# Layer-norm token statistics accumulated in PSUM across the last output tiles, and a broadcast-operand matmul for the normalisation rows

A Trainium2 kernel in Tile, reviewed for correctness before it was run.

## The reference

~~~python
import jax, jax.numpy as jnp
from jax import lax
import numpy as np
D_MODEL = 2048
BATCH = 1
SEQ = 256
DEPTH = 2
GRID_W = 64
HEAD_DIM = 128
NA_HEADS = 4
NA_WIN_ROWS = 8
NA_WIN_COLS = 16
MLA_HEADS = 6
MLA_Q_RANK = 512
MLA_KV_RANK = 256
MLA_NOPE = 128
MLA_ROPE = 64
MLA_V = 128
MLA_Q_BLOCK = 128
ROPE_THETA = 10000.0
SWA_HEADS = 6
SWA_KV_HEADS = 2
SWA_WINDOW = 128
SWA_BLOCK = 128
D_A = NA_HEADS * HEAD_DIM
D_B = MLA_HEADS * MLA_V
D_C = SWA_HEADS * HEAD_DIM
D_MIX = D_A + D_B + D_C
IN_A = 3 * D_A
IN_B = MLA_Q_RANK + MLA_KV_RANK + MLA_ROPE
IN_C = (SWA_HEADS + 2 * SWA_KV_HEADS) * HEAD_DIM
D_IN = IN_A + IN_B + IN_C
D_FF = -(-8 * D_MODEL // (3 * 256)) * 256
DEEPNORM_ALPHA = (2 * DEPTH) ** 0.25
DEEPNORM_BETA = (8 * DEPTH) ** -0.25
LN_EPS = 1e-5
RMS_EPS = 1e-6
NEG_INF = -1e30
kernel_name = "hybrid_parallel_heads_encoder"
def layer_norm(x, g, b):
    xf = x.astype(jnp.float32)
    mu = xf.mean(-1, keepdims=True)
    var = jnp.square(xf - mu).mean(-1, keepdims=True)
    return ((xf - mu) * lax.rsqrt(var + LN_EPS) * g.astype(jnp.float32) + b.astype(jnp.float32)).astype(x.dtype)
def rms_norm(x, g):
    xf = x.astype(jnp.float32)
    ms = jnp.square(xf).mean(-1, keepdims=True)
    return (xf * lax.rsqrt(ms + RMS_EPS) * g.astype(jnp.float32)).astype(x.dtype)
def rope(x, pos):
    half = x.shape[-1] // 2
    inv = ROPE_THETA ** (-jnp.arange(half, dtype=jnp.float32) / half)
    ang = pos.astype(jnp.float32)[:, None] * inv[None, :]
    cos = jnp.cos(ang)[:, None, :]
    sin = jnp.sin(ang)[:, None, :]
    x1 = x[..., :half].astype(jnp.float32)
    x2 = x[..., half:].astype(jnp.float32)
    return jnp.concatenate([x1 * cos - x2 * sin, x2 * cos + x1 * sin], axis=-1).astype(x.dtype)
def neighbourhood_attention(q, k, v, rpb):
    B, S, H, d = q.shape
    rows = S // GRID_W
    kh = min(NA_WIN_ROWS, rows)
    r = jnp.arange(rows)
    r0 = jnp.clip(r - kh // 2, 0, rows - kh)
    row_idx = r0[:, None] + jnp.arange(kh)[None, :]
    col = jnp.arange(GRID_W)
    c0 = jnp.clip(col - NA_WIN_COLS // 2, 0, GRID_W - NA_WIN_COLS)
    col_in = (col[None, :] >= c0[:, None]) & (col[None, :] < c0[:, None] + NA_WIN_COLS)
    qg = q.reshape(B, rows, GRID_W, H, d)
    kg = k.reshape(B, rows, GRID_W, H, d)[:, row_idx]
    vg = v.reshape(B, rows, GRID_W, H, d)[:, row_idx]
    s = jnp.einsum('brqhd,brkwhd->bhrqkw', qg, kg).astype(jnp.float32) * (d ** -0.5)
    roff = row_idx - r[:, None] + (NA_WIN_ROWS - 1)
    coff = jnp.clip(col[None, :] - col[:, None], -(NA_WIN_COLS - 1), NA_WIN_COLS - 1) + (NA_WIN_COLS - 1)
    bias = rpb.astype(jnp.float32)[:, roff[:, None, :, None], coff[None, :, None, :]]
    s = jnp.where(col_in[None, None, None, :, None, :], s + bias[None], NEG_INF)
    p = jax.nn.softmax(s.reshape(B, H, rows, GRID_W, kh * GRID_W), axis=-1)
    p = p.reshape(B, H, rows, GRID_W, kh, GRID_W).astype(v.dtype)
    o = jnp.einsum('bhrqkw,brkwhd->brqhd', p, vg)
    return o.reshape(B, S, H * d)
def latent_attention(c_q, c_kv, k_rope, q_norm_g, kv_norm_g, w_uq, w_ukv, pos):
    B, S, _ = c_q.shape
    H = MLA_HEADS
    q = (rms_norm(c_q, q_norm_g) @ w_uq).reshape(B, S, H, MLA_NOPE + MLA_ROPE)
    q_nope = q[..., :MLA_NOPE]
    q_pe = rope(q[..., MLA_NOPE:], pos)
    kv = (rms_norm(c_kv, kv_norm_g) @ w_ukv).reshape(B, S, H, MLA_NOPE + MLA_V)
    k_nope = kv[..., :MLA_NOPE]
    v = kv[..., MLA_NOPE:]
    k_pe = rope(k_rope[:, :, None, :], pos)[:, :, 0]
    scale = (MLA_NOPE + MLA_ROPE) ** -0.5
    nb = S // MLA_Q_BLOCK
    qn_blocks = q_nope.reshape(B, nb, MLA_Q_BLOCK, H, MLA_NOPE).transpose(1, 0, 2, 3, 4)
    qp_blocks = q_pe.reshape(B, nb, MLA_Q_BLOCK, H, MLA_ROPE).transpose(1, 0, 2, 3, 4)
    def one_block(blk):
        qn, qp = blk
        s = jnp.einsum('bqhd,bkhd->bhqk', qn, k_nope) + jnp.einsum('bqhr,bkr->bhqk', qp, k_pe)
        p = jax.nn.softmax(s.astype(jnp.float32) * scale, axis=-1).astype(v.dtype)
        return jnp.einsum('bhqk,bkhd->bqhd', p, v)
    o = lax.map(one_block, (qn_blocks, qp_blocks))
    return o.transpose(1, 0, 2, 3, 4).reshape(B, S, H * MLA_V)
def windowed_gqa(q, k, v, sink):
    B, S, H, d = q.shape
    hkv = k.shape[2]
    G = H // hkv
    T = SWA_BLOCK
    nb = S // T
    qb = q.reshape(B, nb, T, hkv, G, d)
    def band(x):
        xp = jnp.pad(x.reshape(B, nb, T, hkv, d), ((0, 0), (1, 1), (0, 0), (0, 0), (0, 0)))
        return jnp.concatenate([xp[:, :-2], xp[:, 1:-1], xp[:, 2:]], axis=2)
    kb = band(k)
    vb = band(v)
    s = jnp.einsum('bnqhgd,bnshd->bhgnqs', qb, kb).astype(jnp.float32) * (d ** -0.5)
    blk = jnp.arange(nb)[:, None]
    qpos = blk * T + jnp.arange(T)[None, :]
    kpos = (blk - 1) * T + jnp.arange(3 * T)[None, :]
    dist = jnp.abs(qpos[:, :, None] - kpos[:, None, :])
    valid = (dist <= SWA_WINDOW) & (kpos[:, None, :] >= 0) & (kpos[:, None, :] < S)
    slopes = jnp.asarray(np.array([2.0 ** (-8.0 * (i + 1) / H) for i in range(H)], dtype=np.float32))
    s = s - slopes.reshape(hkv, G)[None, :, :, None, None, None] * dist.astype(jnp.float32)[None, None, None]
    s = jnp.where(valid[None, None, None], s, NEG_INF)
    sink_l = jnp.broadcast_to(sink.astype(jnp.float32).reshape(1, hkv, G, 1, 1, 1), s.shape[:-1] + (1,))
    p = jax.nn.softmax(jnp.concatenate([s, sink_l], axis=-1), axis=-1)[..., :-1].astype(v.dtype)
    o = jnp.einsum('bhgnqs,bnshd->bnqhgd', p, vb)
    return o.reshape(B, S, H * d)
def setup_inputs(seed: int = 0) -> dict:
    key = jax.random.key(seed)
    ks = jax.random.split(key, 20)
    L, D = DEPTH, D_MODEL
    nrm = jax.random.normal
    beta = DEEPNORM_BETA
    col_scale = np.ones((D_IN,), dtype=np.float32)
    col_scale[2 * D_A:3 * D_A] = beta
    v_c0 = IN_A + IN_B + (SWA_HEADS + SWA_KV_HEADS) * HEAD_DIM
    col_scale[v_c0:v_c0 + SWA_KV_HEADS * HEAD_DIM] = beta
    ukv_scale = np.ones((MLA_HEADS, MLA_NOPE + MLA_V), dtype=np.float32)
    ukv_scale[:, MLA_NOPE:] = beta
    ukv_scale = ukv_scale.reshape(-1)
    return {
        "x": nrm(ks[0], (BATCH, SEQ, D), jnp.float32),
        "c": nrm(ks[1], (BATCH, D), jnp.float32),
        "w_ada": nrm(ks[2], (L, D, 6 * D), jnp.float32) * (0.1 * D ** -0.5),
        "b_ada": nrm(ks[3], (L, 6 * D), jnp.float32) * 0.01,
        "w_in": nrm(ks[4], (L, D, D_IN), jnp.float32) * (D ** -0.5) * jnp.asarray(col_scale),
        "na_rpb": nrm(ks[5], (L, NA_HEADS, 2 * NA_WIN_ROWS - 1, 2 * NA_WIN_COLS - 1), jnp.float32) * 0.1,
        "mla_q_norm": 1.0 + 0.02 * nrm(ks[6], (L, MLA_Q_RANK), jnp.float32),
        "mla_kv_norm": 1.0 + 0.02 * nrm(ks[7], (L, MLA_KV_RANK), jnp.float32),
        "mla_w_uq": nrm(ks[8], (L, MLA_Q_RANK, MLA_HEADS * (MLA_NOPE + MLA_ROPE)), jnp.float32) * (MLA_Q_RANK ** -0.5),
        "mla_w_ukv": nrm(ks[9], (L, MLA_KV_RANK, MLA_HEADS * (MLA_NOPE + MLA_V)), jnp.float32) * (MLA_KV_RANK ** -0.5) * jnp.asarray(ukv_scale),
        "swa_sink": nrm(ks[10], (L, SWA_HEADS), jnp.float32) * 0.5,
        "out_norm_g": 1.0 + 0.02 * nrm(ks[11], (L, D_MIX), jnp.float32),
        "w_o": nrm(ks[12], (L, D_MIX, D), jnp.float32) * (D_MIX ** -0.5) * beta,
        "ln1_g": 1.0 + 0.02 * nrm(ks[13], (L, D), jnp.float32),
        "ln1_b": 0.02 * nrm(ks[14], (L, D), jnp.float32),
        "w_gu": nrm(ks[15], (L, D, 2 * D_FF), jnp.float32) * (D ** -0.5),
        "w_down": nrm(ks[16], (L, D_FF, D), jnp.float32) * (D_FF ** -0.5) * beta,
        "ln2_g": 1.0 + 0.02 * nrm(ks[17], (L, D), jnp.float32),
        "ln2_b": 0.02 * nrm(ks[18], (L, D), jnp.float32),
    }
def reference(x, c, w_ada, b_ada, w_in, na_rpb, mla_q_norm, mla_kv_norm, mla_w_uq, mla_w_ukv,
              swa_sink, out_norm_g, w_o, ln1_g, ln1_b, w_gu, w_down, ln2_g, ln2_b):
    B, S, D = x.shape
    pos = jnp.arange(S, dtype=jnp.int32)
    cond = jax.nn.silu(c)
    for l in range(DEPTH):
        mod = cond @ w_ada[l] + b_ada[l]
        sh1, sc1, g1, sh2, sc2, g2 = [m[:, None, :] for m in jnp.split(mod, 6, axis=-1)]
        u = x * (1.0 + sc1) + sh1
        proj = u @ w_in[l]
        pa = proj[..., :IN_A]
        pb = proj[..., IN_A:IN_A + IN_B]
        pc = proj[..., IN_A + IN_B:]
        qa = pa[..., :D_A].reshape(B, S, NA_HEADS, HEAD_DIM)
        ka = pa[..., D_A:2 * D_A].reshape(B, S, NA_HEADS, HEAD_DIM)
        va = pa[..., 2 * D_A:].reshape(B, S, NA_HEADS, HEAD_DIM)
        ya = neighbourhood_attention(qa, ka, va, na_rpb[l])
        cq = pb[..., :MLA_Q_RANK]
        ckv = pb[..., MLA_Q_RANK:MLA_Q_RANK + MLA_KV_RANK]
        kr = pb[..., MLA_Q_RANK + MLA_KV_RANK:]
        yb = latent_attention(cq, ckv, kr, mla_q_norm[l], mla_kv_norm[l], mla_w_uq[l], mla_w_ukv[l], pos)
        dq = SWA_HEADS * HEAD_DIM
        dk = SWA_KV_HEADS * HEAD_DIM
        qc = pc[..., :dq].reshape(B, S, SWA_HEADS, HEAD_DIM)
        kc = pc[..., dq:dq + dk].reshape(B, S, SWA_KV_HEADS, HEAD_DIM)
        vc = pc[..., dq + dk:].reshape(B, S, SWA_KV_HEADS, HEAD_DIM)
        yc = windowed_gqa(qc, kc, vc, swa_sink[l])
        gn = out_norm_g[l]
        y = jnp.concatenate([rms_norm(ya, gn[:D_A]),
                             rms_norm(yb, gn[D_A:D_A + D_B]),
                             rms_norm(yc, gn[D_A + D_B:])], axis=-1)
        x = layer_norm(DEEPNORM_ALPHA * x + (1.0 + g1) * (y @ w_o[l]), ln1_g[l], ln1_b[l])
        u = x * (1.0 + sc2) + sh2
        gu = u @ w_gu[l]
        h = jax.nn.silu(gu[..., :D_FF]) * gu[..., D_FF:]
        x = layer_norm(DEEPNORM_ALPHA * x + (1.0 + g2) * (h @ w_down[l]), ln2_g[l], ln2_b[l])
    return x
_drawn_inputs = setup_inputs
def setup_inputs(seed=0):
    import zlib
    import numpy as np
    out = dict(_drawn_inputs(seed))
    spreads = {}
    factors = {'na_rpb': 3.061,
     'mla_q_norm': 8.0,
     'mla_kv_norm': 6.67,
     'swa_sink': 8.0,
     'out_norm_g': 5.299}
    for name, (base, spread) in spreads.items():
        noise = np.random.default_rng([zlib.crc32(name.encode()), seed]).standard_normal(out[name].shape)
        drawn = base * np.exp(spread * noise) if base else spread * noise
        out[name] = __import__('jax').numpy.asarray(drawn.astype(out[name].dtype))
    for name, factor in factors.items():
        out[name] = (out[name] * factor).astype(out[name].dtype)
    return out
~~~

## The kernel before

This version passed the check below.

Parts that the change does not touch are left out, as marked.

~~~python
import math
from contextlib import ExitStack
import numpy as np
import concourse.bass as bass
import concourse.tile as tile
from concourse import mybir
from concourse._compat import with_exitstack
F32 = mybir.dt.float32
F32R = mybir.dt.float32r
AF = mybir.ActivationFunctionType
ALU = mybir.AluOpType
AX = mybir.AxisListType
PSUM = bass.MemoryType.PSUM
P = 128
D = 2048
S = 256
L = 2
KT = D // P
GRID_W = 64
WIN_COLS = 16
A_HEADS = 4
B_HEADS = 6
C_HEADS = 6
C_KV = 2
ROPE = 64
D_FF = 5632
NFF = D_FF // P
FFG = 4
GSZ = NFF // FFG
ALPHA = (2 * L) ** 0.25
LN_EPS = 1e-5
RMS_EPS = 1e-6
BIG = 1e30
SC_AC = 128 ** -0.5
SC_B = 192 ** -0.5
NVEC = 96 + 64 + 4 + 2 + 16
HK = KT // 2
HB, KO = 6, 12
KS, NS = 11, 12
HO, KC = 7, 10
RES = (0, 1, 2, 3, 4, 5, 6, 7, 20, 21, 16, 17, 18, 19)
ROT = (22, 14, 15, 8, 9, 10, 11, 12, 13)
# ... lines 43 to 66 left out
DEFER = 8
RATE = ((0.19, 0.135, 0.135), (0.04, 0.05, 0.05))
NPOOL = 4
V_ADA, V_LN1G, V_LN1B, V_LN2G, V_LN2B = 0, 96, 112, 128, 144
V_QN, V_KVN, V_GN = 160, 164, 166
C_ID, C_FOLD, C_CS, C_MASK, C_ONES, C_DIST = 0, 128, 256, 512, 576, 704
NCONST = 1088
SLOPES = [float(np.float32(2.0 ** (-8.0 * (i + 1) / C_HEADS))) for i in range(C_HEADS)]
@with_exitstack
def tile_encoder(ctx: ExitStack, tc: tile.TileContext, xT, cB, w_ada, vecs, rpb, sink, consts,
# ... lines 77 to 79 left out
    cst = ctx.enter_context(tc.tile_pool(name="cst", bufs=1))
    wp = ctx.enter_context(tc.tile_pool(name="wp", bufs=1))
    sb = ctx.enter_context(tc.tile_pool(name="sb", bufs=1))
    ps = ctx.enter_context(tc.tile_pool(name="ps", bufs=1, space=PSUM))
    def t2k(name):
        return sb.tile([P, 512], F32, tag="t2k", bufs=T2K, name=name)
    def t2kr(name):
        return sb.tile([P, 512], F32R, tag="t2k", bufs=T2K, name=name)
    def t1k(name):
        return sb.tile([P, S], F32, tag="t1k", bufs=T1K, name=name)
    def tmp(name, tag="tmp", bufs=6):
        return sb.tile([P, S], F32, tag=tag, bufs=bufs, name=name)
    def small(name, n=2):
        return sb.tile([P, n], F32, tag="small", bufs=24, name=name)
    def pg(name):
        return ps.tile([P, 512], F32, tag="g", bufs=4, name=name)
    def pa(tag, bufs, name):
        return ps.tile([P, 512], F32, tag=tag, bufs=bufs, name=name)
    cs = cst.tile([P, NCONST], F32, name="cs")
# ... lines 99 to 104 left out
    cond = cst.tile([P, D], F32, name="cond")
    crow = wp.tile([P, D], F32, tag="raw", bufs=RAWB, name="crow")
    sy.dma_start(out=crow[:1], in_=cB)
    vec = cst.tile([P, L * NVEC], F32, name="vec")
    sy.dma_start(out=vec, in_=vecs)
    snk = cst.tile([P, L * C_HEADS], F32, name="snk")
    nsnk = cst.tile([P, L * C_HEADS], F32, name="nsnk")
# ... lines 112 to 121 left out
    eps_ln = cst.tile([P, 1], F32, name="eps_ln")
    ve.memset(eps_ln, LN_EPS / (ALPHA * ALPHA))
    warm = cst.tile([P, 1], F32, name="warm")
    eps_rms = cst.tile([P, 1], F32, name="eps_rms")
    ve.memset(eps_rms, RMS_EPS)
    ax = cst.tile([P, KT, S], F32, name="ax")
# ... lines 128 to 130 left out
    for l in range(L):
        for part in range(6):
            mods[l, part] = cst.tile([P, KT], F32, name=f"mod{l}_{part}")
# ... lines 134 to 148 left out
    def ada(n):
        for _ in range(n):
# ... lines 151 to 153 left out
            w = wp.tile([P, D], F32, tag="raw", bufs=RAWB, name=f"ada{l}_{part}_{k}")
            sy.dma_start(out=w, in_=w_ada[l, part * KT + k])
            with after(gate[0]), tc.high_priority(100 if l == 0 and part < 2 else -1000):
                ve.tensor_tensor_reduce(out=w, in0=w, in1=cond, op0=ALU.mult, op1=ALU.add, scale=1.0,
                                        scalar=vcol(l, V_ADA + part * KT + k), accum_out=mods[l, part][:, k:k + 1])
            g = ada_group(l, part)
# ... lines 160 to 172 left out
    uid = [0]
    def raw_ins(i):
        return i.ins if hasattr(i, "ins") else i
    def after(*ins):
        st = ExitStack()
        for i in ins:
            if i is not None:
                st.enter_context(tc.issue_after(i))
        return st
    def wload(src, cols, splits, gates=(), lo_eng=None):
        uid[0] += 1
        u = uid[0]
        pace(5.2 * cols / 2048)
        raw = wp.tile([P, 2048], F32, tag="raw", bufs=RAWB, name=f"raw{u}")
# ... lines 187 to 189 left out
        for i, n in enumerate(splits):
            hi = wp.tile([P, 1024], F32R, tag="hi", bufs=HIB, name=f"hi{u}_{i}")
            lo = wp.tile([P, 1024], F32R, tag="lo", bufs=HIB, name=f"lo{u}_{i}")
            eng = lo_eng[i] if lo_eng else ve
            with after(*gates):
                ac.activation(out=hi[:, :n], in_=raw[:, c0:c0 + n], func=AF.Copy)
                eng.tensor_tensor(out=lo[:, :n], in0=raw[:, c0:c0 + n], in1=hi[:, :n].bitcast(F32), op=ALU.subtract)
            res.append((c0, n, hi, lo))
            c0 += n
        def get(c, n):
            for s0, m, hi, lo in res:
                if s0 <= c and c + n <= s0 + m:
                    return hi[:, c - s0:c - s0 + n], lo[:, c - s0:c - s0 + n]
            raise AssertionError
        return get
    def gemm_t(acc, get, c0, X, kts):
        n = len(kts)
        for run in (range(n),):
            for i in run:
                pe.matmul(acc[:], lhsT=get(c0 + i * P, P)[0], rhs=X[kts[i]][:], start=(i == 0), stop=False)
            for i in run:
                last_mm[0] = raw_ins(pe.matmul(acc[:, :S], lhsT=get(c0 + i * P, P)[1], rhs=X[kts[i]][:, :S],
                                               start=False, stop=(i == n - 1)))
    def gemm_last(acc, get, X, kts):
        ops = []
        for i, k in enumerate(kts):
            h, lo = get(i * P, P)
            ops += [(h, X[k][:, :S]), (h, X[k][:, S:]), (lo, X[k][:, :S])]
        for i, (w, x) in enumerate(ops):
            m_ = pe.matmul(acc[:, :S], lhsT=w, rhs=x, start=(i == 0), stop=(i == len(ops) - 1))
        last_mm[0] = raw_ins(m_)
    def gemm_one(acc, get, c0, X, kts):
        for i, k in enumerate(kts):
            h, lo = get(c0 + i * P, P)
            mm_one(acc, h, lo, X[k], i == 0, i == len(kts) - 1)
    def mm_one(acc, h, lo, x, first, end, **kw):
        m_ = pe.matmul(acc[:, :S], lhsT=h, rhs=x[:, :S], start=first, stop=False, **kw)
        pe.matmul(acc[:, :S], lhsT=h, rhs=x[:, S:], start=False, stop=False, **kw)
        last_mm[0] = raw_ins(pe.matmul(acc[:, :S], lhsT=lo, rhs=x[:, :S], start=False, stop=end, **kw))
        return raw_ins(m_)
    def take(acc, dst, scale=1.0):
        ac.activation(out=dst, in_=acc[:, :S], func=AF.Copy, scale=scale)
    def take_add(acc, dst, scale=1.0):
        ve.scalar_tensor_tensor(out=dst, in0=acc[:, :S], scalar=scale, in1=dst, op0=ALU.mult, op1=ALU.add)
    def combine(acc, dst, scale=1.0):
        t = tmp(f"cmb{uid[0]}")
        if isinstance(scale, float):
            ac.activation(out=t, in_=acc[:, S:], func=AF.Copy, scale=scale)
        else:
            ac.activation(out=t, in_=acc[:, S:], func=AF.Identity, scale=scale)
        ve.scalar_tensor_tensor(out=dst, in0=acc[:, :S], scalar=scale, in1=t, op0=ALU.mult, op1=ALU.add)
    def combine_add(acc, dst, scale=1.0):
        t = tmp(f"cma{uid[0]}")
        ac.activation(out=t, in_=acc[:, S:], func=AF.Copy, scale=scale)
        po.tensor_tensor(out=dst, in0=dst, in1=t, op=ALU.add)
        ve.scalar_tensor_tensor(out=dst, in0=acc[:, :S], scalar=scale, in1=dst, op0=ALU.mult, op1=ALU.add)
    def split(u, dst):
        ac.activation(out=dst[:, :S], in_=u, func=AF.Copy)
        return ve.tensor_tensor(out=dst[:, S:], in0=u, in1=dst[:, :S].bitcast(F32), op=ALU.subtract)
    def token_stat(sums, n, cols, st):
        for j, s_ in enumerate(sums):
            for h in range(2):
                c = cols[j] + h
                last_mm[0] = raw_ins(pe.matmul(st[:, c:c + 1], lhsT=s_[:, h * P:(h + 1) * P], rhs=n, start=True,
                                               stop=True))
    inv = {}
    for nm in (512, 256, 768, 2048):
        inv[nm] = cst.tile([P, 1], F32, name=f"inv{nm}")
        ve.memset(inv[nm], 1.0 / nm)
    def rms_bcast(sumsq, n, name, between):
        st = pa("y", 1, f"st_{name}")
        token_stat([sumsq], inv[n], [0], st)
        r = small(f"r_{name}")
        ac.activation(out=r, in_=st[:, 0:2], func=AF.Sqrt, bias=eps_rms[:, 0:1], scale=1.0)
        ve.reciprocal(out=r, in_=r)
        dg = tmp(f"dg_{name}", "dg", 2)
        for h in range(2):
            ve.tensor_scalar(out=dg[:, h * P:(h + 1) * P], in0=ident, scalar1=r[:, h:h + 1], scalar2=None,
                             op0=ALU.mult)
        between()
        bc = pa("y", 1, f"bc_{name}")
        pe.matmul(bc[:, :S], lhsT=ones, rhs=dg[:], start=True, stop=True)
        return bc
    def acc_sq(acc_tile, src, first, name):
        if first:
            ac.activation(out=acc_tile, in_=src, func=AF.Square)
        else:
            t = tmp(name)
            ac.activation(out=t, in_=src, func=AF.Square)
            ve.tensor_tensor(out=acc_tile, in0=acc_tile, in1=t, op=ALU.add)
    def attend_start(name, score, bias, nsink, sinkcol):
        pace(3.0)
# ... lines 282 to 285 left out
        pp = sb.tile([P, 2, S], F32, tag="pp", bufs=2, name=f"pp_{name}")
        for t in range(2):
            st = sc[:, t * S:(t + 1) * S]
            if bias is None:
                ve.tensor_reduce(out=mn[:, t:t + 1], in_=st, axis=AX.X, op=ALU.min)
                src = st
            else:
                ve.tensor_tensor_reduce(out=pp[:, t], in0=st, in1=bias(t), op0=ALU.add, op1=ALU.min,
                                        scale=1.0, scalar=3.0e38, accum_out=mn[:, t:t + 1])
                src = pp[:, t]
            if nsink is not None:
                ve.tensor_tensor(out=mn[:, t:t + 1], in0=mn[:, t:t + 1], in1=nsink, op=ALU.min)
            ac.activation(out=pp[:, t], in_=src, func=AF.Exp, scale=-1.0, bias=mn[:, t:t + 1],
                          accum_out=rs[:, t:t + 1])
        if nsink is not None:
            es = small(f"es_{name}")
            ac.activation(out=es, in_=mn, func=AF.Exp, scale=1.0, bias=sinkcol)
            ve.tensor_tensor(out=rs, in0=rs, in1=es, op=ALU.add)
        ve.reciprocal(out=rs, in_=rs)
        for t in range(2):
            ve.tensor_scalar(out=pp[:, t], in0=pp[:, t], scalar1=rs[:, t:t + 1], scalar2=None, op0=ALU.mult)
        return pp
    def attend_end(name, pp, V, vcol0, yacc):
        ptp = pa("pt", 1, f"ptp_{name}")
        for b in range(2):
            for t in range(2):
                pe.transpose(out=ptp[:, b * S + t * P:b * S + (t + 1) * P], in_=pp[:, t, b * P:(b + 1) * P],
                             identity=ident)
        pt = sb.tile([P, 512], F32, tag="pts", bufs=2, name=f"pt_{name}")
        ac.activation(out=pt, in_=ptp, func=AF.Copy)
        for b in range(2):
            pe.matmul(yacc, lhsT=V[b][:, vcol0:vcol0 + P], rhs=pt[:, b * S:(b + 1) * S],
                      start=(b == 0), stop=(b == 1))
    def qk_score(q, k):
        def f(sc):
            for t in range(2):
                pe.matmul(sc[:, t * S:(t + 1) * S], lhsT=q[:, t * P:(t + 1) * P], rhs=k[:], start=True, stop=True)
        return f
    def first_x(k):
        ada(2)
        if k % 4 == 0:
            sy.dma_start(out=ax[:, k:k + 4], in_=xT[:, k:k + 4])
        u = tmp(f"u0_{k}")
        ac.activation(out=u, in_=ax[:, k], func=AF.Identity, scale=mods[0, 1][:, k:k + 1],
                      bias=mods[0, 0][:, k:k + 1])
        xk = t2kr(f"X0_{k}")
        split(u, xk)
        return xk
    def rms_scale_split(raws, bc, gcol, name):
        res = []
        for i, r in enumerate(raws):
            ve.scalar_tensor_tensor(out=r, in0=r, scalar=gcol(i), in1=bc[:, :S], op0=ALU.mult, op1=ALU.mult)
            y = t2kr(f"{name}_{i}")
            split(r, y)
            res.append(y)
        return res
    live = [None]
    def spin(name, n):
        d_ = pa("s", 2, f"spin{name}")
        with after(last_mm[0]):
            for _ in range(n):
                pe.matmul(d_[:], lhsT=live[0][:, :P], rhs=live[0][:], start=True, stop=True)
    def ln_and_next(l, which, s1, s2, last, q1, a1):
        gb = V_LN1G if which == 1 else V_LN2G
        st = pa("y", 1, f"lnst{l}_{which}")
        spin(f"a{l}_{which}", 6)
        token_stat([s1, s2], inv[2048], [0, 2], st)
        spin(f"b{l}_{which}", 6)
        m = sb.tile([P, 8], F32, tag="lnsm", bufs=2, name=f"lnm{l}_{which}")
        ac.activation(out=m[:, 4:6], in_=st[:, 0:2], func=AF.Square)
        ve.tensor_tensor(out=m[:, 4:6], in0=st[:, 2:4], in1=m[:, 4:6], op=ALU.subtract)
        ac.activation(out=m[:, 6:8], in_=m[:, 4:6], func=AF.Sqrt, bias=eps_ln[:, 0:1], scale=1.0)
        ve.reciprocal(out=m[:, 0:2], in_=m[:, 6:8])
        ve.scalar_tensor_tensor(out=m[:, 2:4], in0=st[:, 0:2], scalar=-1.0, in1=m[:, 0:2],
                                op0=ALU.mult, op1=ALU.mult)
        dg = sb.tile([P, 512], F32, tag="pts", bufs=2, name=f"lndg{l}_{which}")
        bcr = pa("pt", 1, f"lnbr{l}_{which}")
        bcn = pa("y", 1, f"lnbn{l}_{which}")
        for i in range(4):
            d_ = dg[:, i * P:(i + 1) * P]
            if i < 2:
                ve.tensor_scalar(out=d_, in0=ident, scalar1=m[:, i:i + 1], scalar2=None, op0=ALU.mult)
            else:
                ac.activation(out=d_, in_=ident, func=AF.Copy, scale=m[:, i:i + 1])
            if i % 2 == 1:
                last_mm[0] = raw_ins(pe.matmul((bcr if i == 1 else bcn)[:, :S], lhsT=ones,
                                               rhs=dg[:, (i - 1) * P:(i + 1) * P], start=True, stop=True))
        spin(f"c{l}_{which}", 7)
        gates = [(q1, a1), ()]
        if last:
            sbc = sb.tile([P, 512], F32, tag="pts", bufs=2, name="lnsbc")
            ac.activation(out=sbc[:, :S], in_=bcr[:, :S], func=AF.Copy)
            ac.activation(out=sbc[:, S:], in_=bcn[:, :S], func=AF.Copy)
            split_ = KT - NPOOL
            order = list(range(split_))
            for i in range(NPOOL):
                order.insert(3 * i + 2, split_ + i)
            done = set()
            for k in order:
                t = tmp(f"lt{l}_{which}_{k}")
                if k >= split_:
                    po.tensor_tensor(out=t, in0=ax[:, k], in1=sbc[:, :S], op=ALU.mult)
                    po.tensor_tensor(out=t, in0=t, in1=sbc[:, S:], op=ALU.add)
                else:
                    ve.tensor_tensor(out=t, in0=ax[:, k], in1=bcr[:, :S], op=ALU.mult)
                    ve.tensor_tensor(out=t, in0=t, in1=bcn[:, :S], op=ALU.add)
                ac.activation(out=ax[:, k], in_=t, func=AF.Identity, scale=vcol(l, gb + k), bias=vcol(l, gb + KT + k))
                done.add(k)
                j = k - k % 2
                if j in done and j + 1 in done:
                    sy.dma_start(out=out[:, j:j + 2], in_=ax[:, j:j + 2])
            return None, None, None
        sc_, sh_ = (mods[l, 4], mods[l, 3]) if which == 1 else (mods[l + 1, 1], mods[l + 1, 0])
        cf = cst.tile([P, 2, KT], F32, tag="cf", bufs=2, name=f"cf{l}_{which}")
        lg, lb = vcol(l, gb, KT), vcol(l, gb + KT, KT)
        def coef(k0, n):
            a_, b_ = cf[:, 0, k0:k0 + n], cf[:, 1, k0:k0 + n]
            ve.tensor_tensor(out=a_, in0=lg[:, k0:k0 + n], in1=sc_[:, k0:k0 + n], op=ALU.mult)
            ve.tensor_tensor(out=b_, in0=lb[:, k0:k0 + n], in1=sc_[:, k0:k0 + n], op=ALU.mult)
            ve.tensor_tensor(out=b_, in0=b_, in1=sh_[:, k0:k0 + n], op=ALU.add)
        by_k = l == 0 and which == 1
        if not by_k:
            coef(0, KT)
        Xn = {}
        actg = [None]
        def make(k):
            if by_k and k % 4 == 0:
                need(l, 4, k)
                need(l, 3, k)
                coef(k, 4)
            t = tmp(f"lt{l}_{which}_{k}")
            ve.tensor_tensor(out=t, in0=ax[:, k], in1=bcr[:, :S], op=ALU.mult)
            t, t_ = ax[:, k], t
            ve.tensor_tensor(out=t, in0=t_, in1=bcn[:, :S], op=ALU.add)
            u = tmp(f"lu{l}_{which}_{k}")
            xk = t2kr(f"X{l}_{which}_{k}")
            g_, b_ = cf[:, 0, k:k + 1], cf[:, 1, k:k + 1]
            if k < 2:
                a_ = raw_ins(ac.activation(out=xk[:, :S], in_=t, func=AF.Identity, scale=g_, bias=b_))
                if k == 0:
                    actg[0] = a_
                ve.tensor_scalar(out=u, in0=t, scalar1=g_, scalar2=b_, op0=ALU.mult, op1=ALU.add)
                i_ = ve.tensor_tensor(out=xk[:, S:], in0=u, in1=xk[:, :S].bitcast(F32), op=ALU.subtract)
            else:
                ac.activation(out=u, in_=t, func=AF.Identity, scale=g_, bias=b_)
                i_ = split(u, xk)
            later.append((k, l, gb))
            if k == 1:
                gates[1] = (raw_ins(i_), actg[0])
            if k == KT - 1:
                gate[0] = raw_ins(i_)
            Xn[k] = xk
            return xk
        return make, Xn, gates
    later = []
    def affine(n):
        for _ in range(min(n, len(later))):
            k, l_, gb = later.pop(0)
            ac.activation(out=ax[:, k], in_=ax[:, k], func=AF.Identity, scale=vcol(l_, gb + k),
                          bias=vcol(l_, gb + KT + k))
    def residual(l, acc, n, gate_, s1, s2, final, name, one=False):
        if final and (n == KT - 1 or one):
            ve.scalar_tensor_tensor(out=ax[:, n], in0=acc[:, :S], scalar=gate_, in1=ax[:, n], op0=ALU.mult, op1=ALU.add)
        else:
            t = tmp(f"rt_{name}")
            ac.activation(out=t, in_=acc[:, S:], func=AF.Identity, scale=gate_)
            po.tensor_tensor(out=ax[:, n], in0=ax[:, n], in1=t, op=ALU.add)
            ve.scalar_tensor_tensor(out=ax[:, n], in0=acc[:, :S], scalar=gate_, in1=ax[:, n], op0=ALU.mult, op1=ALU.add)
        if final:
            if n == 0:
                ac.activation(out=s1, in_=ax[:, n], func=AF.Copy)
                ac.activation(out=s2, in_=ax[:, n], func=AF.Square)
            else:
                q = tmp(f"rq_{name}")
                i1 = ac.activation(out=q, in_=ax[:, n], func=AF.Square)
                (ve if n == KT - 1 or one else po).tensor_tensor(out=s1, in0=s1, in1=ax[:, n], op=ALU.add)
                d1 = ve.tensor_tensor(out=s2, in0=s2, in1=q, op=ALU.add)
                return raw_ins(d1), raw_ins(i1)
        return None
    allk = list(range(KT))
    made, X, gates = first_x, {}, None
    class Stream:
        def __init__(self, seq, src, name, gates=None, one=False, x=None):
            self.seq, self.src, self.name, self.gates, self.x = seq, src, name, gates, x
            self.pos, self.at, self.cur, self.one = 0, -1, None, one
        def mm(self, acc, n, k, first, end, **kw):
            assert self.seq[self.pos] == (n, k)
            self.load()
# ... lines 474 to 476 left out
            x = (X if self.x is None else self.x)[k]
            if self.one:
                return mm_one(acc, h, lo, x, first, end, **kw)
            pe.matmul(acc[:], lhsT=h, rhs=x[:], start=first, stop=False)
            last_mm[0] = raw_ins(pe.matmul(acc[:, :S], lhsT=lo, rhs=x[:, :S], start=False, stop=end))
        def load(self):
            i = self.pos
            if i % KT == 0 and i != self.at:
                self.at = i
                g_ = self.gates[min(i // KT, 1)] if self.gates else ()
                self.cur = wload(self.src[i // KT], 2048, (1024, 1024), g_)
        def tile(self, n, k0, k1, acc=None):
# ... lines 489 to 491 left out
            return acc
    def head_block(src, made, gates, name):
        accs = [pg(f"{name}_{i}") for i in range(4)] + [pa("s", 2, f"{name}_{i}") for i in range(4, HB)]
        st = Stream(_stream_head(), src, name, gates)
        for n, k in st.seq:
            st.load()
            if k not in X:
                X[k] = made(k)
            st.mm(accs[n], n, k, k == 0, k == KT - 1)
        return accs
    st_in = Stream(_stream0(), w_in[0], "in0", one=True)
    for l in range(L):
        def w_in_tile(n, dst, scale=1.0):
            if l == 0:
                take_add(st_in.tile(n, HK, KT), dst, scale)
                return
            get = wload(w_in[l, HB + n - sum(h < n for h in HEAD1)], 2048, (1024, 1024))
            affine(2)
            acc = pg(f"in{l}_{n}")
            gemm_t(acc, get, 0, X, allk)
            combine(acc, dst, scale)
        def product(acc, get, c0, X_, kts, dst, scale=1.0):
            gemm_one(acc, get, c0, X_, kts)
            take(acc, dst, scale)
        class VProj:
            def __init__(self, src, width, npieces, name):
                self.src, self.width, self.per, self.name, self.acc = src, width, KT // npieces, name, None
            def piece(self, p_):
                def f():
                    if p_ == 0:
                        self.acc = [pg(f"v{self.name}{l}_{h}") for h in range(2)]
                    get = wload(self.src[l, p_], 2048, (1024, 1024))
                    w_ = self.width
                    for j in range(self.per):
# ... lines 526 to 540 left out
            V = None
# ... lines 542 to 545 left out
        nba = sb.tile([P, A_HEADS, 384], F32, tag="nba", bufs=1, name=f"nba{l}")
# ... lines 547 to 573 left out
        if l == 0:
# ... lines 575 to 585 left out
            def first_half(j):
                n = ROT[j]
                half = rot[:, j % 2 * S:(j % 2 + 1) * S]
                take(st_in.tile(n, 0, HK, half), dst[n][0], dst[n][1])
# ... lines 590 to 603 left out
        else:
            sy.dma_start(out=nba, in_=rpb[l])
            X = {}
# ... lines 607 to 618 left out
        Y = [None] * KT
# ... lines 620 to 671 left out
        def v_b():
            vb = sb.tile([P, 2, 768], F32, tag="nba", bufs=1, name=f"vb{l}")
            Vb.extend(vb[:, h] for h in range(2))
            get = wload(w_ukv[l, :, 1536:3072], 1536, (768, 768))
            for h in range(2):
                for j in range(2):
                    acc = pg(f"vb{l}_{h}_{j}")
                    o = acc[:, :384]
                    for k in range(2):
                        hi, lo = get(k * 768 + j * 384, 384)
                        xh = Xkv[k][:, h * P:(h + 1) * P]
                        xl = Xkv[k][:, S + h * P:S + (h + 1) * P]
                        pe.matmul(o, lhsT=xh, rhs=hi, start=(k == 0), stop=False)
                        pe.matmul(o, lhsT=xh, rhs=lo, start=False, stop=False)
                        pe.matmul(o, lhsT=xl, rhs=hi, start=False, stop=(k == 1))
                    ac.activation(out=Vb[h][:, j * 384:(j + 1) * 384], in_=o, func=AF.Copy)
        qn, qp = {}, {}
        def q_pair(g):
            def f():
                get = wload(w_uq[l, g], 2048, (1024, 1024))
                for j in range(2):
                    h = 2 * g + j
                    acc = pg(f"qn{l}_{h}")
                    qn[h] = t1k(f"qn{l}_{h}")
                    product(acc, get, (2 * j) * 512, Xq, [0, 1, 2, 3], qn[h], -SC_B)
                    acc = pg(f"qp{l}_{h}")
                    qp[h] = t1k(f"qp{l}_{h}")
                    product(acc, get, (2 * j + 1) * 512, Xq, [0, 1, 2, 3], qp[h], -SC_B)
                    ve.tensor_tensor(out=qp[h], in0=qp[h], in1=cossin, op=ALU.mult)
            return f
        def head_b(h):
            def score(sc):
                for t in range(2):
                    o = sc[:, t * S:(t + 1) * S]
                    pe.matmul(o, lhsT=qn[h][:, t * P:(t + 1) * P], rhs=kn[h][:], start=True, stop=False)
                    pe.matmul(o, lhsT=qp[h][:, t * P:(t + 1) * P], rhs=kpe[:], start=False, stop=True)
            return attend_start(f"b{l}_{h}", score, None, None, None)
        def values_c():
# ... lines 710 to 714 left out
        weave("b", B_HEADS, head_b, Vb, lambda h: h * P, 4, [q_pair(1), q_pair(2)] + fc[4:8],
              (None, vc_.piece(0), values_c))
        so = Stream(_stream_o(), w_o[l], f"o{l}", one=l == 0, x=Y)
        oacc = {}
        def o_part(n, tag, bufs, k0=0, k1=KC):
            def f():
                if k0 == 0:
                    oacc[n] = pa(tag, bufs, f"oh{l}_{n}")
                for k in range(k0, k1):
                    so.mm(oacc[n], n, k, k == 0, False)
            return f
        def head_c(h):
            nb = sb.tile([P, 384], F32, tag="nbc", bufs=2, name=f"nbc{l}_{h}")
            po.tensor_scalar(out=nb, in0=dist, scalar1=SLOPES[h], scalar2=None, op0=ALU.mult)
            return attend_start(f"c{l}_{h}", qk_score(qc[h], kc[h // (C_HEADS // C_KV)]),
                                lambda t: nb[:, (1 - t) * P:(1 - t) * P + S],
                                nsnk[:, l * C_HEADS + h:l * C_HEADS + h + 1],
                                snk[:, l * C_HEADS + h:l * C_HEADS + h + 1])
        hk_ = KC // 2
        weave("c", C_HEADS, head_c, vc_.V, lambda h: h // (C_HEADS // C_KV) * P, 10,
              [o_part(0, "g", 4), o_part(1, "g", 4), o_part(2, "g", 4, 0, hk_), o_part(2, "g", 4, hk_, KC),
               o_part(3, "g", 4, 0, hk_), o_part(3, "g", 4, hk_, KC)],
              (o_part(4, "s", 2), o_part(5, "s", 2), o_part(6, "pt", 1)))
        affine(KT)
        s1, s2 = t1k(f"s1_{l}_1"), t1k(f"s2_{l}_1")
        for k in range(KC, KT):
            for n in range(HO):
                so.mm(oacc[n], n, k, False, k == KT - 1)
        for n in range(KT):
            need(l, 2, KT - 1 if l else n)
            if n == KT - 4:
                need(l, 3, KT - 1 if l else KT - 1 - DEFER // 2)
                credit[1] = 0.0
            if n < HO:
                acc = oacc[n]
            else:
                get = wload(w_o[l, n], 2048, (1024, 1024))
                acc = pg(f"o{l}_{n}")
                if n == KT - 1 or l == 0:
                    gemm_last(acc, get, Y, allk)
                else:
                    gemm_t(acc, get, 0, Y, allk)
            r_ = residual(l, acc, n, mods[l, 2][:, n:n + 1], s1, s2, True, f"o{l}_{n}", l == 0)
            if n == KT - 3:
                lastr = r_
        live[0] = Y[KT - 1]
        made, X, gates = ln_and_next(l, 1, s1, s2, False, *lastr)
        X = {}
        parts = {}
        if l == 0:
            accs = [pg(f"gu0_h{i}") for i in range(4)] + [pa("s", 2, f"gu0_h{i}") for i in range(4, HB)]
            st_gu = Stream(_stream_gu0(), w_gu[0], "gu0", gates, one=True)
            for k in range(KS):
                for n in range(HB):
                    st_gu.load()
                    if k not in X:
                        X[k] = made(k)
                    st_gu.mm(accs[n], n, k, k == 0, k == KS - 1)
            for n in range(NS):
                parts[n] = t1k(f"gup{n}")
                take(accs[n] if n < HB else st_gu.tile(n, 0, KS), parts[n])
                if n >= HB - 1:
                    k0, k1 = [KS + (KT - KS) * (n - HB + i) // (NS - HB) for i in (1, 2)]
                    for k in range(k0, min(k1, KT)):
                        X[k] = made(k)
        else:
            head = head_block(w_gu[l], made, gates, f"gu{l}_h")
        mix = {}
        for g in range(FFG):
            credit[1] = RATE[l][1 if g == 0 else 2]
            H = []
            for j in range(GSZ):
                f = g * GSZ + j
                hs = []
                for w in range(2):
                    if 2 * f + w in parts:
                        u = parts[2 * f + w]
                        take_add(st_gu.tile(2 * f + w, KS, KT), u)
                        hs.append(u)
                        continue
                    if 2 * f + w < HB and l:
                        acc = head[2 * f + w]
                    else:
                        get = wload(w_gu[l, 2 * f + w], 2048, (1024, 1024))
                        acc = pg(f"gu{l}_{f}_{w}")
                        gemm_t(acc, get, 0, X, allk)
                    u = t1k(f"gu{l}_{f}_{w}")
                    combine(acc, u)
                    hs.append(u)
                if 2 * f >= NS:
                    affine(2)
                ac.activation(out=hs[0], in_=hs[0], func=AF.Silu)
                ve.tensor_tensor(out=hs[1], in0=hs[0], in1=hs[1], op=ALU.mult)
                hk = t2kr(f"H{l}_{f}")
                split(hs[1], hk)
                H.append(hk)
                if g == FFG - 1:
                    for n in range(2 * j, min(2 * j + 2, KT)):
                        need(l, 5, KT - 1 if l else n)
                        ve.scalar_tensor_tensor(out=ax[:, n], in0=mix[n], scalar=mods[l, 5][:, n:n + 1],
                                                in1=ax[:, n], op0=ALU.mult, op1=ALU.add)
            c1 = (GSZ + 1) // 2
            credit[1] = RATE[l][2]
            if g == FFG - 1:
                s1, s2 = t1k(f"s1_{l}_2"), t1k(f"s2_{l}_2")
            for n in range(KT):
                if g == FFG - 1 and n == 2:
                    ac.activation(out=warm, in_=eps_ln, func=AF.Sqrt)
                if g == FFG - 1 and n == KT - 5:
                    if l + 1 < L:
                        need(l + 1, 0)
                        need(l + 1, 1)
                    credit[1] = 0.0
                get = wload(w_dn[l, g, n], GSZ * P, (c1 * P, (GSZ - c1) * P))
                acc = pg(f"dn{l}_{g}_{n}")
                if g == FFG - 1 and n == KT - 1:
                    gemm_last(acc, get, H, list(range(GSZ)))
                else:
                    gemm_t(acc, get, 0, H, list(range(GSZ)))
                if g < FFG - 1:
                    if g == 0:
                        mix[n] = t1k(f"mix{l}_{n}")
                        combine(acc, mix[n])
                    else:
                        combine_add(acc, mix[n])
                    continue
                r_ = residual(l, acc, n, mods[l, 5][:, n:n + 1], s1, s2, g == FFG - 1, f"dn{l}_{g}_{n}")
                if n == KT - 3:
                    lastr = r_
        live[0] = H[GSZ - 1]
        made, X, gates = ln_and_next(l, 2, s1, s2, l == L - 1, *lastr)
_OUT = (P, KT, S)
def _feature_cols(a):
    a = np.asarray(a)
    return a.reshape(-1, P).T
def _lhs_tiles(w):
    k, n = w.shape
    t = w.reshape(k // P, P, n // P, P).transpose(2, 1, 0, 3)
    return np.ascontiguousarray(t).reshape(n // P, P, k)
def _pack(inp):
    f = {k: np.asarray(v) for k, v in inp.items()}
    a = {}
    a["xT"] = np.ascontiguousarray(f["x"][0].T.reshape(KT, P, S).transpose(1, 0, 2))
# ... lines 858 to 875 left out
    con[:, C_FOLD:C_FOLD + P] = np.tile(np.eye(ROPE), (2, 2))
# ... lines 877 to 884 left out
    con[:, C_MASK:C_MASK + GRID_W] = np.tile(np.where(inside, 0.0, BIG), (2, 1))
# ... lines 886 to 890 left out
    for l in range(L):
# ... lines 892 to 899 left out
        else:
            t = t[list(HEAD1) + [n for n in range(t.shape[0]) if n not in HEAD1]]
            t[:HB] = _pieces(t, _stream_head())
        w_in.append(t)
# ... lines 904 to 931 left out
_ORDER = ["xT", "cB", "w_ada", "vecs", "rpb", "sink", "consts", "w_in", "w_va", "w_vc", "w_uq",
          "w_ukv", "w_o", "w_gu", "w_dn"]
def kernel(**inputs):
# ... lines 935 to 939 left out
    for nm in _ORDER:
        arr = packed[nm]
        arrays[f"in_{nm}"] = arr
        args.append(nc.dram_tensor(f"in_{nm}", arr.shape, mybir.dt.from_np(arr.dtype), kind="ExternalInput").ap())
    args.append(nc.dram_tensor("out_0", _OUT, F32, kind="ExternalOutput").ap())
# ... lines 945 to 950 left out
~~~

## The change

The change shortens the serial tail before each layer norm. The partial sums over the first fourteen feature tiles are sent to the token-statistics matmul inside the last projection GEMM. The last two tiles are then added to the same PSUM columns straight from `ax` and their squares, so no elementwise running sum stands on the critical path. The diagonal tile that broadcast the mean and reciprocal deviation is replaced by a matmul whose stationary operand is a zero-step view of `m` and whose moving operand is the identity. The second-to-last output tile also uses the single-accumulator GEMM, and the square-root table warm-up is held behind the last Silu.

~~~diff
--- before.py
+++ after.py
@@ -209,14 +209,16 @@
                 pe.matmul(acc[:], lhsT=get(c0 + i * P, P)[0], rhs=X[kts[i]][:], start=(i == 0), stop=False)
             for i in run:
                 last_mm[0] = raw_ins(pe.matmul(acc[:, :S], lhsT=get(c0 + i * P, P)[1], rhs=X[kts[i]][:, :S],
                                                start=False, stop=(i == n - 1)))
-    def gemm_last(acc, get, X, kts):
+    def gemm_last(acc, get, X, kts, between=None):
         ops = []
         for i, k in enumerate(kts):
             h, lo = get(i * P, P)
             ops += [(h, X[k][:, :S]), (h, X[k][:, S:]), (lo, X[k][:, :S])]
         for i, (w, x) in enumerate(ops):
+            if between and i == len(ops) - 12:
+                between()
             m_ = pe.matmul(acc[:, :S], lhsT=w, rhs=x, start=(i == 0), stop=(i == len(ops) - 1))
         last_mm[0] = raw_ins(m_)
     def gemm_one(acc, get, c0, X, kts):
         for i, k in enumerate(kts):
@@ -344,33 +346,41 @@
         d_ = pa("s", 2, f"spin{name}")
         with after(last_mm[0]):
             for _ in range(n):
                 pe.matmul(d_[:], lhsT=live[0][:, :P], rhs=live[0][:], start=True, stop=True)
-    def ln_and_next(l, which, s1, s2, last, q1, a1):
+    stat = {}
+    def ln_sums(l, which, pairs, first, end):
+        if first:
+            stat[0] = pa("y", 1, f"lnst{l}_{which}")
+        for j, pair in enumerate(pairs):
+            for c in range(4):
+                with after(opened_[0] if first and j == 0 and c else None):
+                    m_ = raw_ins(pe.matmul(stat[0][:, c:c + 1], lhsT=pair[c // 2][:, c % 2 * P:(c % 2 + 1) * P],
+                                           rhs=inv[2048], start=first and j == 0 and c == 0,
+                                           stop=end and j == len(pairs) - 1, skip_group_check=True))
+                if first and j == 0 and c == 0:
+                    opened_[0] = m_
+        last_mm[0] = m_
+    opened_ = [None]
+    def ln_and_next(l, which, ends, last, q1, a1):
         gb = V_LN1G if which == 1 else V_LN2G
-        st = pa("y", 1, f"lnst{l}_{which}")
-        spin(f"a{l}_{which}", 6)
-        token_stat([s1, s2], inv[2048], [0, 2], st)
+        ln_sums(l, which, [(ax[:, KT - 2], ends[KT - 2])], False, False)
+        spin(f"a{l}_{which}", 1)
+        ln_sums(l, which, [(ax[:, KT - 1], ends[KT - 1])], False, True)
+        st = stat[0]
         spin(f"b{l}_{which}", 6)
         m = sb.tile([P, 8], F32, tag="lnsm", bufs=2, name=f"lnm{l}_{which}")
         ac.activation(out=m[:, 4:6], in_=st[:, 0:2], func=AF.Square)
         ve.tensor_tensor(out=m[:, 4:6], in0=st[:, 2:4], in1=m[:, 4:6], op=ALU.subtract)
         ac.activation(out=m[:, 6:8], in_=m[:, 4:6], func=AF.Sqrt, bias=eps_ln[:, 0:1], scale=1.0)
         ve.reciprocal(out=m[:, 0:2], in_=m[:, 6:8])
         ve.scalar_tensor_tensor(out=m[:, 2:4], in0=st[:, 0:2], scalar=-1.0, in1=m[:, 0:2],
                                 op0=ALU.mult, op1=ALU.mult)
-        dg = sb.tile([P, 512], F32, tag="pts", bufs=2, name=f"lndg{l}_{which}")
         bcr = pa("pt", 1, f"lnbr{l}_{which}")
         bcn = pa("y", 1, f"lnbn{l}_{which}")
         for i in range(4):
-            d_ = dg[:, i * P:(i + 1) * P]
-            if i < 2:
-                ve.tensor_scalar(out=d_, in0=ident, scalar1=m[:, i:i + 1], scalar2=None, op0=ALU.mult)
-            else:
-                ac.activation(out=d_, in_=ident, func=AF.Copy, scale=m[:, i:i + 1])
-            if i % 2 == 1:
-                last_mm[0] = raw_ins(pe.matmul((bcr if i == 1 else bcn)[:, :S], lhsT=ones,
-                                               rhs=dg[:, (i - 1) * P:(i + 1) * P], start=True, stop=True))
+            last_mm[0] = raw_ins(pe.matmul((bcr if i < 2 else bcn)[:, i % 2 * P:(i % 2 + 1) * P],
+                                           lhsT=m[:, i:i + 1].to_broadcast([P, P]), rhs=ident, start=True, stop=True))
         spin(f"c{l}_{which}", 7)
         gates = [(q1, a1), ()]
         if last:
             sbc = sb.tile([P, 512], F32, tag="pts", bufs=2, name="lnsbc")
@@ -443,9 +453,9 @@
             k, l_, gb = later.pop(0)
             ac.activation(out=ax[:, k], in_=ax[:, k], func=AF.Identity, scale=vcol(l_, gb + k),
                           bias=vcol(l_, gb + KT + k))
     def residual(l, acc, n, gate_, s1, s2, final, name, one=False):
-        if final and (n == KT - 1 or one):
+        if final and (n >= KT - 2 or one):
             ve.scalar_tensor_tensor(out=ax[:, n], in0=acc[:, :S], scalar=gate_, in1=ax[:, n], op0=ALU.mult, op1=ALU.add)
         else:
             t = tmp(f"rt_{name}")
             ac.activation(out=t, in_=acc[:, S:], func=AF.Identity, scale=gate_)
@@ -457,9 +467,11 @@
                 ac.activation(out=s2, in_=ax[:, n], func=AF.Square)
             else:
                 q = tmp(f"rq_{name}")
                 i1 = ac.activation(out=q, in_=ax[:, n], func=AF.Square)
-                (ve if n == KT - 1 or one else po).tensor_tensor(out=s1, in0=s1, in1=ax[:, n], op=ALU.add)
+                if n >= KT - 2:
+                    return q
+                (ve if one or n == KT - 3 else po).tensor_tensor(out=s1, in0=s1, in1=ax[:, n], op=ALU.add)
                 d1 = ve.tensor_tensor(out=s2, in0=s2, in1=q, op=ALU.add)
                 return raw_ins(d1), raw_ins(i1)
         return None
     allk = list(range(KT))
@@ -739,8 +751,11 @@
         s1, s2 = t1k(f"s1_{l}_1"), t1k(f"s2_{l}_1")
         for k in range(KC, KT):
             for n in range(HO):
                 so.mm(oacc[n], n, k, False, k == KT - 1)
+        ends = {}
+        def sums_in():
+            ln_sums(l, 1, [(s1, s2)], True, False)
         for n in range(KT):
             need(l, 2, KT - 1 if l else n)
             if n == KT - 4:
                 need(l, 3, KT - 1 if l else KT - 1 - DEFER // 2)
@@ -749,17 +764,19 @@
                 acc = oacc[n]
             else:
                 get = wload(w_o[l, n], 2048, (1024, 1024))
                 acc = pg(f"o{l}_{n}")
-                if n == KT - 1 or l == 0:
-                    gemm_last(acc, get, Y, allk)
+                if n >= KT - 2 or l == 0:
+                    gemm_last(acc, get, Y, allk, sums_in if n == KT - 1 else None)
                 else:
                     gemm_t(acc, get, 0, Y, allk)
             r_ = residual(l, acc, n, mods[l, 2][:, n:n + 1], s1, s2, True, f"o{l}_{n}", l == 0)
             if n == KT - 3:
                 lastr = r_
+            elif n > KT - 3:
+                ends[n] = r_
         live[0] = Y[KT - 1]
-        made, X, gates = ln_and_next(l, 1, s1, s2, False, *lastr)
+        made, X, gates = ln_and_next(l, 1, ends, False, *lastr)
         X = {}
         parts = {}
         if l == 0:
             accs = [pg(f"gu0_h{i}") for i in range(4)] + [pa("s", 2, f"gu0_h{i}") for i in range(4, HB)]
@@ -779,8 +796,9 @@
                         X[k] = made(k)
         else:
             head = head_block(w_gu[l], made, gates, f"gu{l}_h")
         mix = {}
+        silu = [None]
         for g in range(FFG):
             credit[1] = RATE[l][1 if g == 0 else 2]
             H = []
             for j in range(GSZ):
@@ -802,9 +820,9 @@
                     combine(acc, u)
                     hs.append(u)
                 if 2 * f >= NS:
                     affine(2)
-                ac.activation(out=hs[0], in_=hs[0], func=AF.Silu)
+                silu[0] = raw_ins(ac.activation(out=hs[0], in_=hs[0], func=AF.Silu))
                 ve.tensor_tensor(out=hs[1], in0=hs[0], in1=hs[1], op=ALU.mult)
                 hk = t2kr(f"H{l}_{f}")
                 split(hs[1], hk)
                 H.append(hk)
@@ -816,20 +834,24 @@
             c1 = (GSZ + 1) // 2
             credit[1] = RATE[l][2]
             if g == FFG - 1:
                 s1, s2 = t1k(f"s1_{l}_2"), t1k(f"s2_{l}_2")
+                ends = {}
+                def sums_in():
+                    ln_sums(l, 2, [(s1, s2)], True, False)
             for n in range(KT):
                 if g == FFG - 1 and n == 2:
-                    ac.activation(out=warm, in_=eps_ln, func=AF.Sqrt)
+                    with after(silu[0]):
+                        ac.activation(out=warm, in_=eps_ln, func=AF.Sqrt)
                 if g == FFG - 1 and n == KT - 5:
                     if l + 1 < L:
                         need(l + 1, 0)
                         need(l + 1, 1)
                     credit[1] = 0.0
                 get = wload(w_dn[l, g, n], GSZ * P, (c1 * P, (GSZ - c1) * P))
                 acc = pg(f"dn{l}_{g}_{n}")
-                if g == FFG - 1 and n == KT - 1:
-                    gemm_last(acc, get, H, list(range(GSZ)))
+                if g == FFG - 1 and n >= KT - 2:
+                    gemm_last(acc, get, H, list(range(GSZ)), sums_in if n == KT - 1 else None)
                 else:
                     gemm_t(acc, get, 0, H, list(range(GSZ)))
                 if g < FFG - 1:
                     if g == 0:
@@ -840,10 +862,12 @@
                     continue
                 r_ = residual(l, acc, n, mods[l, 5][:, n:n + 1], s1, s2, g == FFG - 1, f"dn{l}_{g}_{n}")
                 if n == KT - 3:
                     lastr = r_
+                elif n > KT - 3:
+                    ends[n] = r_
         live[0] = H[GSZ - 1]
-        made, X, gates = ln_and_next(l, 2, s1, s2, l == L - 1, *lastr)
+        made, X, gates = ln_and_next(l, 2, ends, l == L - 1, *lastr)
 _OUT = (P, KT, S)
 def _feature_cols(a):
     a = np.asarray(a)
     return a.reshape(-1, P).T
~~~

## The check

The check is the build for the chip, then a run in the instruction-level simulator with its race detector on. The run must end, and the outputs must be finite and agree with the reference within bounds. The ways it can end:

A. it passes
B. a data race: two accesses to the same memory (SBUF, PSUM or DRAM) that nothing orders, a PSUM bank conflict among them
C. a semaphore race: a wait that different increments can meet, or an increment or clear that is not ordered with a wait and can change what the wait sees
D. deadlock or hang: instructions wait on each other for ever, whether the build finds the cycle, the simulator stops, or the run times out
E. NaN or inf turns up in an output or on the way
F. wrong values: finite, but they differ from the reference by more than the check allows
G. a read of memory that was never written or still holds another tile's data, or an access out of bounds
H. the build refuses the kernel: no space, an operand or instruction that the hardware rules do not allow, or a check of the builder such as low-precision accumulation
I. the chip stops the program with an error

## The review, before the run

**PSUM accumulation in `stat[0]` (most delicate).** Four columns of one bank receive three rounds of matmuls.
- Only round one, column 0, has `start=True`. By the Trainium skill's page "PSUM — Partial Sum Buffer", such a matmul clears the written-bits of the whole 2 KiB bank over the quadrants written. Later matmuls overwrite where a bit is clear and add where it is set.
- Columns 1 to 3 must therefore follow column 0. They share no bytes with it, so byte dependencies alone might not order them. `after(opened_[0] if first and j == 0 and c else None)` adds that edge. `opened_[0]` is set at c == 0 of the same call, so it is not stale.
- Rounds two and three rewrite the same columns and are ordered behind round one by write-after-write. No second `start=True` reaches the bank.
- Interleaved groups are covered by `skip_group_check=True`.

**Coverage of the sum.**
- `sums_in` runs inside `gemm_last` for n = 15, at op 36 of 48 (`w_o`) or 21 of 33 (`w_dn`). In program order `s1` and `s2` then hold n = 0..13, because `residual` returns `q` early for n >= 14.
- Tiles 14 and 15 come from `(ax[:, KT - 2], ends[KT - 2])` and the KT - 1 pair. Every tile is counted once.
- Columns 0 and 1 come from `pair[0]` and columns 2 and 3 from `pair[1]`, as the readers of `st[:, 0:2]` and `st[:, 2:4]` expect.

**GEMM form against evacuation.** `residual` now reads only `acc[:, :S]` for n >= 14. Both call sites use `gemm_last` for n >= KT - 2, which sums all three products there. HO is 7, so these tiles never come from `oacc`. The halves agree in both layers.

**Return types.** n == 13 still returns the (VectorE, ScalarE) pair for `lastr`, and n = 14, 15 return `q` into `ends`. Both callers unpack accordingly. `ends` is reset before each use.

**Slots.**
- Banks are g 4 + s 2 + pt 1 + y 1 = 8, unchanged. `stat[0]` takes "y" earlier than before. The earlier holders are the attention and RMS tiles, or the previous `bcn`, and their last readers precede the final GEMM. `bcn` takes "y" after `st` is read, and its matmuls already depend on `m`, so there is no cycle.
- The two `q` tiles hold 2 of 6 "tmp" slots until their matmuls. n = 14 and 15 do not allocate `rt_`, and nothing on that path needs more than four others.
- "pts" loses a user, and `s1` and `s2` free sooner.

**Hazards on `ax`.** The PE now reads `ax[:, 14]` and `ax[:, 15]`. Later writes by `make` or the last-layer loop are write-after-read on a tracked tile. Those writes also need `bcr`, which comes after the statistics.

**Broadcast matmul.**
- With lhsT[k, j] = m[k, i] and rhs the identity, out[j, n] = m[n, i], the value the old ones × diagonal product gave.
- i = 0, 1 fill `bcr[:, :256]` and i = 2, 3 fill `bcn[:, :256]`, so no column is left unwritten.
- The second `start=True` in each bank clears bits, not data, and nothing accumulates afterwards.
- All operands are fp32, and columns 0 to 3 of `m` are written on all partitions. The zero step lies in the free dimension, so the partition rule holds.

**Scheduling.** `with after(silu[0])` joins two ScalarE instructions, and `silu[0]` is set earlier in the same pass. The `sums_in` matmuls wait on n = 13's adds, which do not depend on tile 15's GEMM, so PE cannot block itself.

**Numerics.** The mean and E[x²] are the same sums in another fp32 order.

**Least trust.** The first is the bank shared by four open columns with one opening matmul. The second is whether the builder and the dependency tracker accept a zero-step stationary fp32 operand from `to_broadcast([P, P])`. The first is closed by the explicit edge. In the second, shape and dtype are legal and no stated rule forbids it.

Chances: A 87%, B 2%, C 1%, D 2%, E 1%, F 3%, G 1%, H 3%, I 0%.

Forecast: A

## The result

The version passed the check.

## An earlier try

An earlier version of this change deadlocked:

~~~text
DeadlockException: Deadlock detected!
Tile nbc1_2_14035 (needed by I-14036, InstTensorScalarPtr from kernel.py::740) is waiting for a slot of tag 'nbc' of pool 'sb' (bufs=2); all of that tag's slots are held by nbc1_0_13920, nbc1_1_13971.
Tile gu0_h5_4171 (needed by I-4208, InstMatmult from kernel.py::228) is waiting for a slot of tag 's' of pool 'ps' (bufs=2); all of that tag's slots are held by gu0_h4_4170, lnbn0_1_4152.
Tile hi53_0_4344 (needed by I-4346, InstActivation from kernel.py::195) is waiting for a slot of tag 'hi' of pool 'wp' (bufs=4); all of that tag's slots are held by hi51_0_4174, hi51_1_4178, hi52_0_4259, hi52_1_4263.
Tile ada0_4_12_4619 (needed by I-4620, InstDMACopy from kernel.py::155) is waiting for a slot of tag 'raw' of pool 'wp' (bufs=4); all of that tag's slots are held by raw53_4342, raw54_4416, raw55_4501, raw56_4584.
If the tiles on a line above must be live at the same time, raise bufs= for their tag or give some of them another tag.
  line 969, in kernel: with tile.TileContext(nc) as tc:
~~~

From that version to this one:

~~~diff
--- before.py
+++ after.py
@@ -370,19 +370,19 @@
         spin(f"b{l}_{which}", 6)
         m = sb.tile([P, 8], F32, tag="lnsm", bufs=2, name=f"lnm{l}_{which}")
         ac.activation(out=m[:, 4:6], in_=st[:, 0:2], func=AF.Square)
         ve.tensor_tensor(out=m[:, 4:6], in0=st[:, 2:4], in1=m[:, 4:6], op=ALU.subtract)
         ac.activation(out=m[:, 6:8], in_=m[:, 4:6], func=AF.Sqrt, bias=eps_ln[:, 0:1], scale=1.0)
         ve.reciprocal(out=m[:, 0:2], in_=m[:, 6:8])
         ve.scalar_tensor_tensor(out=m[:, 2:4], in0=st[:, 0:2], scalar=-1.0, in1=m[:, 0:2],
                                 op0=ALU.mult, op1=ALU.mult)
         bcr = pa("pt", 1, f"lnbr{l}_{which}")
-        bcn = pa("s", 2, f"lnbn{l}_{which}")
+        bcn = pa("y", 1, f"lnbn{l}_{which}")
         for i in range(4):
             last_mm[0] = raw_ins(pe.matmul((bcr if i < 2 else bcn)[:, i % 2 * P:(i % 2 + 1) * P],
                                            lhsT=m[:, i:i + 1].to_broadcast([P, P]), rhs=ident, start=True, stop=True))
         spin(f"c{l}_{which}", 7)
         gates = [(q1, a1), ()]
         if last:
             sbc = sb.tile([P, 512], F32, tag="pts", bufs=2, name="lnsbc")
             ac.activation(out=sbc[:, :S], in_=bcr[:, :S], func=AF.Copy)
             ac.activation(out=sbc[:, S:], in_=bcn[:, :S], func=AF.Copy)
~~~

## Why

The tool message on the earlier try shows one fragile point: which bank tag `bcn` may hold. That try differed from this version in one line, `bcn = pa("s", 2, f"lnbn{l}_{which}")`, and it deadlocked.

**Code order in layer 0, first norm.**
- `bcn` (`lnbn0_1`) is written in `ln_and_next`. Every `make(k)` reads it.
- `gu0_h4` and `gu0_h5` are written after it and the last spin tile, in the `for k in range(KS)` loop, from tag "s" with two slots. The first write of `gu0_h5` is at k = 0, n = 5. That loop calls `make` only for k = 0..10.
- The `range(NS)` loop makes the rest. With KS = 11 and HB = 6, n = 6 makes k = 11, n = 7 makes 12, and so on up to n = 10, which makes 15. So the last read of `bcn` stands after the whole accumulation in `gu0_h5`.

**The cycle.**
- `gu0_h5` waits for a slot held by `lnbn0_1`, which frees only after `make(15)`.
- `make(12)` runs `need(l, 4, k)`, and `coef(12, 4)` reads the column of `mods[0, 4]` that `ada0_4_12` produces. That load waits for a "raw" slot held by `raw53` to `raw56`.
- `raw53` waits to be split into `hi53_0`. The four "hi" slots are held by the two halves of `hi51` and `hi52`.
- The stream takes one load per 16 products. The 66 products of the block plus 11 each for tiles 6 and 7 make 88, hence six loads before `make(12)`. That fits `raw51` to `raw56`.
- Counted from 0, the products into `gu0_h5` among the first 32 are numbers 5, 11, 17, 23 and 29. The halves of `hi51` and `hi52` cover 0–7, 8–15, 16–23 and 24–31, so each of the four feeds `gu0_h5`.

The `nbc1_2` line of the message looks like a bystander. It is layer 1 bias work that ran ahead, and its slots are held by earlier layer 1 heads.

**Why this version is free of it.** `bcn = pa("y", 1, ...)` leaves both "s" slots to the two accumulators once the spin tiles are done. `bcn` follows `st` in the single "y" slot. `st` is last read in computing `m`, which the `bcn` matmuls need anyway. No printed line asks for "y" between `bcn` and `make(15)` here.

**Written-bits.** Only round one, column 0 has `start=True`. The edge `with after(opened_[0] if first and j == 0 and c else None)` keeps columns 1 to 3 behind it. If column 1 came first, the clear would make its next round overwrite, losing tiles 0 to 13 from that column (not run).

**Sum coverage.** `if n >= KT - 2: return q` keeps tiles 14 and 15 out of `s1` and `s2`, and the two later rounds bring each in once, the values from `ax` and the squares from `ends`. Without that return, tile 14 would already be in `s1` and `s2` when `sums_in` reads them, and `ends` would receive a pair of instructions in place of `q` (not run).

**GEMM form.** `residual` now ignores `acc[:, S:]` for n >= 14, and both callers use `gemm_last` there. Changing only `residual` would drop the weight-hi times activation-lo product of tile 14 wherever `gemm_t` still made it. Changing only the callers would make `residual` read columns that `gemm_last` does not write (not run).

**Broadcast.** With lhsT[k, j] = m[k, i] and the identity as rhs, each output row holds m[:, i]. The run accepted the zero-step operand.

**Not settled.** No run removes the `opened_` edge, so its necessity is not shown. The bodies of `need` and `weave` are left out. Whether the change saves time is not shown.

## On a chip

The Trainium skill's page "PSUM — Partial Sum Buffer" says a mistake with the written-bits gives wrong numbers and no error on the chip, so the one-opener scheme still deserves a comparison on hardware. Nothing shown measures a zero-step fp32 stationary operand like `m[:, i:i + 1].to_broadcast([P, P])` on a chip.

## The review in hindsight

The forecast was right. For deadlock the deciding step was "`bcn` takes "y" after `st` is read, and its matmuls already depend on `m`, so there is no cycle." For values, the deciding steps were the single `start=True` and the count of each tile once.

There is one gap. The review placed the least trust in the written-bits and the zero-step operand, while the earlier try shows that the lifetime of `bcn` was a narrow place too. The version reviewed gives `bcn` the same tag as the kernel before. The review said of earlier "y" holders that "their last readers precede the final GEMM", which is right for the readers printed, but it did not count where those readers stand. `make(15)` comes only at n = 10 of the `range(NS)` loop, after weight and ada loads that compete for "hi" and "raw". The printed indices give that count. With it, the review could have said that no printed line asks for "y" in that stretch, whereas `gu0_h4` and `gu0_h5` ask for "s" there.

## What to carry to other kernels

When a long-lived tile changes its tag, find its last reader in code order and list every tile of the new tag first written before that reader. Then check whether that reader's own inputs, such as late weight or modulation loads, need slots that only the waiting tile's work can free. When several accumulations in disjoint columns share the same PSUM bank and quadrants on trn2 and are open at once, let only the first matmul issued there clear the written-bits, and check that the others are ordered behind it.
